# A change to a kernel

A Trainium2 kernel in Tile. Each change is traced through the code before it is run; then its result is given, and at the end why.

## The inputs

From the reference program:

~~~python
D_MODEL = 1024
BATCH = 1
SEQ = 512
DEPTH = 2
N_A_LAYERS = DEPTH // 2
N_B_LAYERS = DEPTH - N_A_LAYERS
RMS_EPS = 1e-6
RET_HEADS = D_MODEL // 256
RET_QK_DIM = D_MODEL // RET_HEADS
RET_V_DIM = 2 * D_MODEL // RET_HEADS
RET_IN_WIDTH = 6 * D_MODEL
RET_CHUNK = 128
RET_ROT_BASE = 10000.0
GN_EPS = 1e-6
ATT_HEADS = 16
ATT_HEAD_DIM = D_MODEL // ATT_HEADS
DIL_GROUPS = ((128, 1), (512, 4), (2048, 16))
N_GROUPS = 3
ATT_BLOCK = 128
ROPE_THETA = 500000.0
ROPE_DIMS = ATT_HEAD_DIM // 4
Q_WIDTH = N_GROUPS * ATT_HEADS * ATT_HEAD_DIM
D_FF = 2816
CONV_WIDTH = 3
kernel_name = "yoco_retention_dilated_attn_convffn"
_drawn_inputs = setup_inputs
def setup_inputs(seed: int = 0) -> dict:
    key = jax.random.key(seed)
    ks = jax.random.split(key, 17)
    f32 = jnp.float32
    def nrm(k, shape, fan_in):
        return jax.random.normal(k, shape, f32) * (fan_in ** -0.5)
    def gain(k, shape):
        return 1.0 + 0.02 * jax.random.normal(k, shape, f32)
    return {
        "x": jax.random.normal(ks[0], (BATCH, SEQ, D_MODEL), f32),
        "ret_w_in": nrm(ks[1], (N_A_LAYERS, D_MODEL, RET_IN_WIDTH), D_MODEL),
        "ret_w_out": nrm(ks[2], (N_A_LAYERS, RET_HEADS * RET_V_DIM, D_MODEL), RET_HEADS * RET_V_DIM),
        "ret_gn_gain": gain(ks[3], (N_A_LAYERS, RET_HEADS * RET_V_DIM)),
        "kv_norm": gain(ks[4], (D_MODEL,)),
        "att_w_kv": nrm(ks[5], (D_MODEL, 2 * Q_WIDTH), D_MODEL),
        "att_w_q": nrm(ks[6], (N_B_LAYERS, D_MODEL, Q_WIDTH), D_MODEL),
        "att_w_o": nrm(ks[7], (N_B_LAYERS, ATT_HEADS * ATT_HEAD_DIM, D_MODEL), ATT_HEADS * ATT_HEAD_DIM),
        "norm_mix_pre": gain(ks[8], (DEPTH, D_MODEL)),
        "norm_mix_post": gain(ks[9], (DEPTH, D_MODEL)),
        "norm_ffn_pre": gain(ks[10], (DEPTH, D_MODEL)),
        "norm_ffn_post": gain(ks[11], (DEPTH, D_MODEL)),
        "ffn_w_up": nrm(ks[12], (DEPTH, D_MODEL, 2 * D_FF), D_MODEL),
        "ffn_conv_w": nrm(ks[13], (DEPTH, CONV_WIDTH, D_FF), CONV_WIDTH),
        "ffn_conv_b": 0.02 * jax.random.normal(ks[14], (DEPTH, D_FF), f32),
        "ffn_w_down": nrm(ks[15], (DEPTH, D_FF, D_MODEL), D_FF),
    }
def setup_inputs(seed=0):
    import zlib
    import numpy as np
    out = dict(_drawn_inputs(seed))
    spreads = {}
    factors = {'ret_gn_gain': 2.715, 'kv_norm': 14.56, 'norm_ffn_post': 3.268, 'ffn_conv_b': 3.209}
    for name, (base, spread) in spreads.items():
        noise = np.random.default_rng([zlib.crc32(name.encode()), seed]).standard_normal(out[name].shape)
        drawn = base * np.exp(spread * noise) if base else spread * noise
        out[name] = __import__('jax').numpy.asarray(drawn.astype(out[name].dtype))
    for name, factor in factors.items():
        out[name] = (out[name] * factor).astype(out[name].dtype)
    return out
~~~

## The kernel

This version passes the check below.

~~~python
from contextlib import ExitStack
from itertools import chain
import numpy as np
import concourse.bass as bass
import concourse.tile as tile
from concourse import mybir
from concourse._compat import with_exitstack
F32 = mybir.dt.float32
F32R = mybir.dt.float32r
BF16 = mybir.dt.bfloat16
AF = mybir.ActivationFunctionType
ALU = mybir.AluOpType
PSUM = bass.MemoryType.PSUM
P = 128
SEQ = 512
D = 1024
NB = SEQ // P
KT = D // P
RET_HEADS = 4
HEADS = 16
HD = 64
FF = 2816
FT = FF // P
EPS = 1e-6
NEG = -1e30
def _tables():
    f32 = np.float32
    tok = np.arange(SEQ)
    inv = (f32(1.0) / np.power(f32(10000.0), np.linspace(0.0, 1.0, 128, dtype=f32), dtype=f32)).astype(f32)
    ang = (inv[:, None] * tok.astype(f32)[None, :]).astype(f32).astype(np.float64)
    rot = np.stack([np.cos(ang), np.sin(ang)], axis=1)
    lg = np.log((1.0 - 2.0 ** (-5.0 - np.arange(RET_HEADS))).astype(f32)).astype(f32).astype(np.float64)
    diff = tok[None, :] - tok[:P, None]
    dec = np.where(diff[None] >= 0, np.exp(np.maximum(diff, 0)[None] * lg[:, None, None]), 0.0) / 16.0
    q, k = np.arange(P)[:, None], np.arange(2 * P)[None, :]
    dist = q + P - k
    m1 = np.where((dist >= 0) & (dist <= P), 0.0, NEG)
    k = k[:, :P]
    m2 = np.where(k <= q, 0.0, NEG)
    m3 = np.where((k <= q) & (k % 4 == q % 4), 0.0, NEG)
    mask = np.concatenate([m1, m2, m3], axis=1)
    inv = np.power(f32(500000.0), -np.arange(0, 16, 2).astype(f32) / f32(16.0), dtype=f32)
    ang = (inv[:, None] * tok.astype(f32)[None, :]).astype(f32).astype(np.float64)
    rope = np.zeros((P, 2, SEQ))
    rope[:, 0] = 1.0
    for h in (0, HD):
        rope[h : h + 8, 0] = rope[h + 8 : h + 16, 0] = np.cos(ang)
        rope[h : h + 8, 1] = -np.sin(ang)
        rope[h + 8 : h + 16, 1] = np.sin(ang)
    ts = {"rot": rot, "dec": dec, "ident": np.eye(P), "mask": mask, "rope": rope}
    return {n: np.ascontiguousarray(t.astype(f32)) for n, t in ts.items()}
def _run(gen):
    for _ in gen:
        pass
def _take(gen, n):
    for _ in range(n):
        next(gen)
def _weave(gen, fill, per):
    due = 0.0
    for _ in gen:
        due += per
        while due >= 1:
            due -= 1
            next(fill, None)
@with_exitstack
def trunk(ctx: ExitStack, tc: tile.TileContext, a, out):
    nc = tc.nc
    const = ctx.enter_context(tc.tile_pool(name="const", bufs=1))
    wts = ctx.enter_context(tc.tile_pool(name="wts", bufs=1))
    norm = ctx.enter_context(tc.tile_pool(name="norm", bufs=1))
    small = ctx.enter_context(tc.tile_pool(name="small", bufs=6))
    ps = ctx.enter_context(tc.tile_pool(name="ps", bufs=2, space=PSUM))
    x = [const.tile([P, D], F32, name=f"x{b}", tag=f"x{b}") for b in range(NB)]
    m = [const.tile([P, D], F32, name=f"m{b}", tag=f"m{b}") for b in range(NB)]
    hi = const.tile([P, KT, SEQ], F32R, name="hT_hi")
    lo = const.tile([P, KT, SEQ], F32R, name="hT_lo")
    ident = const.tile([P, P], F32, name="ident")
    nc.sync.dma_start(out=x[0], in_=a["x"][0:P, :])
    nc.sync.dma_start(out=ident, in_=a["ident"])
    nhalf = const.tile([P, 1], F32, name="nhalf")
    nc.gpsimd.memset(nhalf, -0.5)
    blk = lambda b: slice(b * P, (b + 1) * P)
    half = lambda c: slice(c * 512, (c + 1) * 512)
    cols = [const.tile([P, P], F32, name=f"cols{l}", tag=f"cols{l}") for l in range(2)]
    def load_cols(l):
        rows = small.tile([P, P], F32, name="rows", tag="rows", bufs=1)
        nc.sync.dma_start(out=rows[0:66, :], in_=a["ffn_conv_w"][l].rearrange("i (f p) -> (i f) p", p=P))
        nc.sync.dma_start(out=rows[66:88, :], in_=a["ffn_conv_b"][l].rearrange("(f p) -> f p", p=P))
        n = 88
        if l == 0:
            nc.sync.dma_start(out=rows[88:104, :], in_=a["ret_gn_gain"][0].rearrange("(f p) -> f p", p=P))
            nc.sync.dma_start(out=rows[104:112, :], in_=a["kv_norm"].rearrange("(f p) -> f p", p=P))
            nc.sync.dma_start(out=rows[112:120, :], in_=a["norm_mix_pre"][1].rearrange("(f p) -> f p", p=P))
            n = 120
        pt = ps.tile([P, 512], F32, name="pt", tag="tr")
        nc.tensor.transpose(out=pt[:, 0:n], in_=rows[0:n, :], identity=ident[0:n, 0:n])
        nc.vector.tensor_copy(out=cols[l][:, 0:n], in_=pt[:, 0:n])
    def gain_rows(row):
        t = norm.tile([P, D], F32, name="gain", tag="gain", bufs=2)
        nc.sync.dma_start(out=t, in_=row.partition_broadcast(P))
        return t
    def fetch(src, gain=None):
        raw = wts.tile([P, D], F32, name="raw", tag="raw", bufs=RAW)
        dst = raw if len(src.shape) == 2 else raw.rearrange("p (k n) -> p k n", n=src.shape[2])
        nc.sync.dma_start(out=dst, in_=src)
        if gain is not None:
            nc.gpsimd.tensor_mul(out=dst, in0=dst, in1=gain.unsqueeze(2).broadcast_to(list(src.shape)))
        return raw
    def parts(raw):
        lo = wts.tile([P, D], F32R, name="wlo", tag="wlo", bufs=WB)
        hi = wts.tile([P, D], F32R, name="whi", tag="whi", bufs=WB)
        nc.scalar.copy(out=hi, in_=raw)
        nc.vector.tensor_sub(out=lo, in0=raw, in1=hi.bitcast(F32))
        return hi, lo
    def unit(src, gain=None):
        return parts(fetch(src, gain))
    RAW, WB = 3, 5
    def cols_of(w, n0, nt=1, k0=0):
        nk = D // (P * nt)
        return w[k0 : k0 + nk * P, n0 : n0 + nt * P].rearrange("(k p) n -> p k n", p=P)
    def cols_unit(w, n0, nt=1, k0=0, gain=None):
        return unit(cols_of(w, n0, nt, k0), gain)
    def split(src, hi, lo, scale=None):
        if scale is None:
            nc.scalar.copy(out=hi, in_=src)
            nc.vector.tensor_sub(out=lo, in0=src, in1=hi.bitcast(F32))
        else:
            nc.scalar.activation(hi, src, AF.Copy, scale=scale)
            nc.vector.scalar_tensor_tensor(
                out=lo, in0=src, scalar=scale, in1=hi.bitcast(F32), op0=ALU.mult, op1=ALU.subtract
            )
    def mm3(o, l, r, start, stop):
        nc.tensor.matmul(o, lhsT=l[0], rhs=r[0], start=start, stop=False)
        nc.tensor.matmul(o, lhsT=l[0], rhs=r[1], start=False, stop=False)
        nc.tensor.matmul(o, lhsT=l[1], rhs=r[0], start=False, stop=stop)
    def rstd(v, tag):
        r = small.tile([P, 1], F32, name="r_" + tag, tag="r_" + tag)
        nc.gpsimd.tensor_tensor(out=r, in0=v, in1=nhalf, op=ALU.pow)
        return r
    def squares(t, ss, c):
        junk = norm.tile([P, 512], BF16, name="junk", tag="junk", bufs=1)
        nc.scalar.activation(junk, t[:, half(c)], AF.Square, scale=D**-0.5, accum_out=ss[:, c : c + 1])
    def rms(ss):
        v = small.tile([P, 1], F32, name="v_rms", tag="v_rms")
        nc.gpsimd.tensor_scalar(
            out=v, in0=ss[:, 0:1], scalar1=ss[:, 1:2], scalar2=EPS, op0=ALU.add, op1=ALU.add
        )
        return rstd(v, "rms")
    def prenorm(b, gain):
        ss = small.tile([P, 2], F32, name="ss", tag="ss")
        for c in range(2):
            squares(x[b], ss, c)
        r = rms(ss)
        yield
        hs = []
        for c in range(2):
            h = norm.tile([P, 512], F32, name="h", tag="h", bufs=4)
            if gain is None:
                nc.vector.tensor_scalar(out=h, in0=x[b][:, half(c)], scalar1=r, scalar2=None, op0=ALU.mult)
            else:
                nc.vector.scalar_tensor_tensor(
                    out=h, in0=x[b][:, half(c)], scalar=r, in1=gain[:, half(c)], op0=ALU.mult, op1=ALU.mult
                )
            hs.append(h)
        yield
        for c in range(2):
            pt = ps.tile([P, 4, P], F32, name="pt", tag="tr")
            for j in range(4):
                nc.tensor.transpose(out=pt[:, j, :], in_=hs[c][:, blk(j)], identity=ident)
            split(pt, hi[:, c * 4 : c * 4 + 4, blk(b)], lo[:, c * 4 : c * 4 + 4, blk(b)])
    def accumulate(src, dst, first):
        if first:
            nc.scalar.copy(out=dst, in_=src)
        else:
            nc.vector.tensor_add(out=dst, in0=src, in1=dst)
    def contract(left, w, first, tag="po", after=None):
        for b in range(NB):
            for c in range(2):
                po = ps.tile([P, 512], F32, name="po", tag=tag, bufs=4 if tag == "mm" else 2)
                for j in range(len(w)):
                    mm3(po, left(j, b), (w[j][0][:, half(c)], w[j][1][:, half(c)]), j == 0, j == len(w) - 1)
                    if j < len(w) - 1:
                        yield
                accumulate(po, m[b][:, half(c)], first)
                if after is not None:
                    after(b, c)
                yield
    ordered = {mybir.EngineType.PE, mybir.EngineType.DVE, mybir.EngineType.Activation, mybir.EngineType.Pool}
    def finish(left, w, row, then, ahead=(), tag="po"):
        gain = gain_rows(row)
        ss, steps, raws, units = {}, {}, [], []
        def block(b):
            r = rs[b]
            for c in range(2):
                xs = x[b][:, half(c)]
                nc.vector.scalar_tensor_tensor(
                    out=xs, in0=m[b][:, half(c)], scalar=r, in1=xs, op0=ALU.mult, op1=ALU.add
                )
                if then is None:
                    nc.sync.dma_start(out=out[blk(b), half(c)], in_=xs)
            if then is not None:
                yield from then(b)
        rs = {}
        def after(b, c):
            if c == 0:
                ss[b] = small.tile([P, 2], F32, name="ss", tag="ss")
                steps[b] = block(b)
            mb = m[b][:, half(c)]
            squares(m[b], ss[b], c)
            nc.gpsimd.tensor_mul(out=mb, in0=mb, in1=gain[:, half(c)])
            if c == 0:
                if b >= 1:
                    next(steps[b - 1], None)
                if b >= 2:
                    next(steps[b - 2], None)
                if ahead and b in (1, 2):
                    raws.append(fetch(*ahead[b - 1]))
            else:
                rs[b] = rms(ss[b])
                if ahead and b == 1:
                    units.append(parts(raws[0]))
                if ahead and b == 2:
                    raws.append(fetch(*ahead[2]))
                if ahead and b == 3:
                    units.append(parts(raws[1]))
                if b >= 1:
                    next(steps[b - 1], None)
        _run(contract(left, w, False, tag, after))
        if ahead:
            units.append(parts(raws[2]))
        next(steps[NB - 1], None)
        def one():
            next(steps[NB - 2], None)
            units.append(unit(*ahead[3]))
            next(steps[NB - 1])
        return units, [one, lambda: next(steps[NB - 1], None)]
    def retention(pool, post, then, ahead):
        w_in, w_out = a["ret_w_in"][0], a["ret_w_out"][0]
        with pool as tmp:
            rot = tmp.tile([P, 2, SEQ], F32, name="rot", bufs=1)
            def proj_rows(n0, evac, by_block=False):
                pm = [ps.tile([P, 512], F32, name="pm", tag="mm", bufs=4) for _ in range(NB)]
                def part(u, w, b):
                    for j in range(2):
                        k = u * 2 + j
                        r = [t[:, half(j)] for t in w]
                        mm3(pm[b], (hi[:, k, blk(b)], lo[:, k, blk(b)]), r, k == 0, k == KT - 1)
                        yield
                load = lambda u: cols_unit(w_in, n0, nt=4, k0=u * 2 * P)
                if by_block:
                    w = [load(u) for u in range(4)]
                    for b in range(NB):
                        _run(prenorm(b, gpre))
                        for u in range(4):
                            yield from part(u, w[u], b)
                else:
                    for u in range(4):
                        w = load(u)
                        for b in range(NB):
                            yield from part(u, w, b)
                for b in range(NB):
                    evac(b, pm[b])
            def rotated(n0, name):
                t = tmp.tile([P, 2, SEQ], F32, name=name, tag=name, bufs=1)
                p = []
                for i in range(2):
                    pm = ps.tile([P, 512], F32, name="pm", tag="mm", bufs=4)
                    w = cols_unit(w_in, n0 + i * P)
                    for k in range(KT):
                        mm3(pm, [t[:, blk(k)] for t in w], (hi[:, k, :], lo[:, k, :]), k == 0, k == KT - 1)
                        yield
                    p.append(pm)
                u = [tmp.tile([P, SEQ], F32, name="t", tag="t", bufs=3) for _ in range(2)]
                for i in range(2):
                    nc.vector.tensor_mul(out=t[:, i, :], in0=p[i], in1=rot[:, 0, :])
                    nc.vector.tensor_mul(out=u[1 - i], in0=p[i], in1=rot[:, 1, :])
                nc.vector.tensor_sub(out=t[:, 0, :], in0=t[:, 0, :], in1=u[0])
                nc.vector.tensor_add(out=t[:, 1, :], in0=t[:, 1, :], in1=u[1])
                return t
            def project(h, res):
                g = [tmp.tile([P, 512], F32, name="g", tag="g", bufs=4) for _ in range(NB)]
                v = [[tmp.tile([P, 512], F32R, name=n, tag=n, bufs=4) for n in ("vh", "vl")] for _ in range(NB)]
                yield from proj_rows(
                    4 * D + h * 512, lambda b, p: nc.scalar.activation(g[b], p, AF.Silu), by_block=h == 0
                )
                if h == 0:
                    nc.sync.dma_start(out=rot, in_=a["rot"])
                    load_cols(0)
                    load_cols(1)
                q = yield from rotated(h * 256, "q")
                k = yield from rotated(D + h * 256, "k")
                yield from proj_rows(2 * D + h * 512, lambda b, p: split(p, *v[b]))
                res += [q, k, v, g]
            def attend(h, u_, q, k, v, g):
                tag = "po" if h < last else "mm"
                dec = tmp.tile([P, SEQ], F32, name="dec", tag="dec", bufs=1)
                nc.sync.dma_start(out=dec, in_=a["dec"][h])
                st = []
                for kb in range(NB):
                    n = SEQ - kb * P
                    s = ps.tile([P, 512], F32, name="s", tag=tag, bufs=4 if tag == "mm" else 2)
                    for j in range(2):
                        nc.tensor.matmul(
                            s[:, 0:n],
                            lhsT=k[:, j, kb * P : (kb + 1) * P],
                            rhs=q[:, j, kb * P :],
                            start=j == 0,
                            stop=j == 1,
                        )
                    t = tmp.tile([P, SEQ], F32, name="t", tag="t", bufs=3)
                    nc.vector.tensor_mul(out=t[:, 0:n], in0=s[:, 0:n], in1=dec[:, 0:n])
                    st.append([tmp.tile([P, n], F32R, name=f"s{c}{kb}", tag=f"s{c}{kb}", bufs=1) for c in "hl"])
                    split(t[:, 0:n], *st[kb])
                    yield
                if h < RET_HEADS - 1:
                    uh = tmp.tile([P, 4, SEQ], F32R, name="uh", tag="uh", bufs=1)
                    ul = tmp.tile([P, 4, SEQ], F32R, name="ul", tag="ul", bufs=1)
                else:
                    uh, ul = hi[:, 0:4, :], lo[:, 0:4, :]
                u_ += [uh, ul]
                us = []
                for b in range(NB):
                    y = ps.tile([P, 512], F32, name="y", tag=tag, bufs=4 if tag == "mm" else 2)
                    for kb in range(b + 1):
                        c = (b - kb) * P
                        mm3(y, [t[:, c : c + P] for t in st[kb]], v[kb], kb == 0, kb == b)
                    bn = small.tile([P, 6], F32, name="bn", tag="bn")
                    mv = small.tile([P, 2], F32, name="mv", tag="mv")
                    nc.vector.bn_stats(out=bn, in_=y)
                    nc.vector.bn_aggr(out=mv, in_=bn)
                    v_gn = small.tile([P, 1], F32, name="v_gn", tag="v_gn")
                    nc.vector.tensor_scalar(out=v_gn, in0=mv[:, 1:2], scalar1=EPS, scalar2=None, op0=ALU.add)
                    r = rstd(v_gn, "gn")
                    u = tmp.tile([P, 512], F32, name="u", tag="t", bufs=3)
                    nc.vector.scalar_tensor_tensor(
                        out=u, in0=y, scalar=mv[:, 0:1], in1=g[b], op0=ALU.subtract, op1=ALU.mult
                    )
                    nc.vector.tensor_scalar(out=u, in0=u, scalar1=r, scalar2=None, op0=ALU.mult)
                    us.append(u)
                    yield
                    if b > 0:
                        transposed(h, b - 1, us[b - 1], uh, ul)
                        yield
                yield
                transposed(h, NB - 1, us[NB - 1], uh, ul)
                yield
            def transposed(h, b, u, uh, ul):
                pt = ps.tile([P, 512], F32, name="pt", tag="tr")
                for j in range(4):
                    nc.tensor.transpose(out=pt[:, blk(j)], in_=u[:, blk(j)], identity=ident)
                for j in range(4):
                    gain = cols[0][:, 88 + h * 4 + j : 89 + h * 4 + j]
                    split(pt[:, blk(j)], uh[:, j, blk(b)], ul[:, j, blk(b)], gain)
            def out_weights(h):
                return [unit(w_out[(h * 4 + j) * P : (h * 4 + j + 1) * P, :]) for j in range(4)]
            def out_left(u):
                return lambda j, b: [t[:, j, blk(b)] for t in u]
            def project_out(h, u):
                yield from contract(out_left(u), out_weights(h), h == 0)
            gpre = gain_rows(a["norm_mix_pre"][0])
            for b in range(1, NB):
                nc.sync.dma_start(out=x[b], in_=a["x"][blk(b), :])
            last = RET_HEADS - 1
            cur, u = [], []
            _run(project(0, cur))
            for h in range(1, RET_HEADS):
                nxt, u = [], []
                fill = project(h, nxt)
                _weave(attend(h - 1, u, *cur), fill, 2.5)
                _run(fill)
                if h < last:
                    _run(project_out(h - 1, u))
                cur = nxt
            fill = project_out(last - 1, u)
            u = []
            _weave(attend(last, u, *cur), fill, 2)
            _run(fill)
            w = out_weights(last)
            return finish(out_left(u), w, post, then, ahead)
    def ffn_first(l):
        w_up = a["ffn_w_up"][l]
        return [(cols_of(w_up, f * P + g * FF),) for f in range(2) for g in range(2)]
    def ffn(l, pool, post, then, late, ahead=()):
        w_up, w_down = a["ffn_w_up"][l], a["ffn_w_down"][l]
        cw = lambda i, f: cols[l][:, i * FT + f : i * FT + f + 1]
        with pool as tmp:
            def up_mm(pm, w, s):
                for k in range(KT):
                    c = slice(k * P, (k + 1) * P)
                    mm3(pm[:, s], (w[0][:, c], w[1][:, c]), (hi[:, k, s], lo[:, k, s]), k == 0, k == KT - 1)
            def gated(f, pg, pv):
                t = tmp.tile([P, SEQ], F32, name="conv", tag="conv", bufs=2)
                nc.scalar.activation(t, pg, AF.Identity, bias=cw(3, f), scale=cw(2, f))
                for i in (1, 0):
                    d = 2 - i
                    nc.vector.scalar_tensor_tensor(
                        out=t[:, d:], in0=pg[:, : SEQ - d], scalar=cw(i, f), in1=t[:, d:], op0=ALU.mult, op1=ALU.add
                    )
                nc.scalar.activation(t, t, AF.Gelu_apprx_tanh)
                act = tmp.tile([P, SEQ], F32, name="act", tag="act", bufs=2)
                nc.vector.tensor_mul(out=act, in0=t, in1=pv)
                ah = tmp.tile([P, SEQ], F32R, name="ah", tag="ah", bufs=9)
                al = tmp.tile([P, SEQ], F32R, name="al", tag="al", bufs=9)
                split(act, ah, al)
                return ah, al
            def up(f):
                w = cols_unit(w_up, f * P), cols_unit(w_up, FF + f * P)
                pm = [ps.tile([P, 512], F32, name="pm", tag="mm", bufs=4) for _ in range(2)]
                for g in range(2):
                    up_mm(pm[g], w[g], slice(0, SEQ))
                return gated(f, *pm)
            def up_first(units, late):
                pm = [ps.tile([P, 512], F32, name="pm", tag="mm", bufs=4) for _ in range(4)]
                for i in range(4):
                    if i == 3:
                        late[1]()
                    up_mm(pm[i], units[i], slice(0, SEQ // 2))
                    if i == 0:
                        late[0]()
                for i in range(4):
                    up_mm(pm[i], units[i], slice(SEQ // 2, SEQ))
                return [gated(f, pm[2 * f], pm[2 * f + 1]) for f in range(2)]
            def down(fs, act):
                w = [unit(w_down[f * P : (f + 1) * P, :]) for f in fs]
                return lambda j, b: [t[:, blk(b)] for t in act[j]], w
            bounds = [0, *range(2, FT + 1, 4)]
            prev = None
            for n, (f0, f1) in enumerate(zip(bounds, bounds[1:])):
                act = up_first(*late) if n == 0 else [up(f) for f in range(f0, f1)]
                if prev is not None:
                    _run(contract(*down(*prev), n == 1))
                prev = (range(f0, f1), act)
            l, w = down(*prev)
            return finish(l, w, post, then, ahead)
    w_kv, w_q, w_o = a["att_w_kv"], a["att_w_q"][0], a["att_w_o"][0]
    g_kv, g_q = cols[0][:, 104:112], cols[0][:, 112:120]
    def att_first():
        return [
            (cols_of(w_kv, 0), g_kv),
            (cols_of(w_q, 0), g_q),
            *((cols_of(w_kv, 3 * D, 2, u * 512), g_kv[:, u * 4 : u * 4 + 4]) for u in range(2)),
        ]
    def attention(pool, post, then, late, ahead):
        def row_cols(t, rb):
            return t[:, rb * P : (rb + 1) * P] if rb < 4 else t[:, rb - 4 :: 4]
        with pool as tmp:
            rope = tmp.tile([P, 2, SEQ], F32, name="rope", bufs=1)
            nc.sync.dma_start(out=rope, in_=a["rope"])
            mask = tmp.tile([P, 512], F32, name="mask", bufs=1)
            nc.sync.dma_start(out=mask, in_=a["mask"])
            vtiles = [tmp.tile([P, 2, 192], F32, name=f"v{i}", tag=f"v{i}") for i in range(16)]
            for v in vtiles:
                nc.gpsimd.memset(v[:, :, HD : 2 * HD], 1.0)
            slots = [m[i // 2][:, half(i % 2)] for i in range(8)]
            swap = [i + 8 if i < 8 else i - 8 if i < 16 else i for i in range(32)]
            def values(qd, g, res, w=None):
                pm = [ps.tile([P, 2, 256], F32, name="pm", tag="mm", bufs=4) for _ in range(2)]
                n0 = 3 * D + g * D + qd * 256
                if w is None:
                    w = [cols_unit(w_kv, n0, nt=2, k0=u * 512, gain=g_kv[:, u * 4 : u * 4 + 4]) for u in range(2)]
                vs = []
                for rb in range(4):
                    for k in range(KT):
                        l = [row_cols(t[:, k, :], rb + (4 if g else 0)) for t in (hi, lo)]
                        r = [t[:, (k % 4) * 256 : (k % 4 + 1) * 256] for t in w[k // 4]]
                        first, end = k == 0 and rb % 2 == 0, k == KT - 1 and rb % 2 == 1
                        mm3(pm[rb // 2][:, rb % 2, :], l, r, first, end)
                        if k % 2 == 1 and k < KT - 1:
                            yield
                    if rb % 2 == 1:
                        for i in (rb - 1, rb):
                            v = vtiles[(4 + 4 * g if g else qd % 2 * 4) + i]
                            nc.scalar.copy(
                                out=v.rearrange("p h (s d) -> p h s d", s=3)[:, :, 0:3:2, :],
                                in_=pm[rb // 2][:, i % 2, :].rearrange("p (h s d) -> p h s d", h=2, s=2),
                            )
                            vs.append(v)
                    if rb == 3:
                        res.append(vs)
                    yield
            def rotated(w, n0, gain, res, halves=1, wu=None):
                pm = ps.tile([P, 512], F32, name="pm", tag="mm", bufs=4)
                if wu is None:
                    wu = cols_unit(w, n0, gain=gain)
                n = SEQ // halves
                for i in range(halves):
                    s = slice(i * n, i * n + n)
                    for k in range(KT):
                        mm3(pm[:, s], [t[:, blk(k)] for t in wu], (hi[:, k, s], lo[:, k, s]), k == 0, k == KT - 1)
                        if k < KT - 1:
                            yield
                    if i < halves - 1:
                        yield
                t = slots.pop(0)
                slots.append(t)
                u = tmp.tile([P, SEQ], F32, name="sh", tag="sh", bufs=1)
                nc.vector.stream_shuffle(out=u, in_=pm, mask=swap)
                nc.vector.tensor_mul(out=t, in0=pm, in1=rope[:, 0, :])
                nc.gpsimd.tensor_mul(out=u, in0=u, in1=rope[:, 1, :])
                nc.gpsimd.tensor_add(out=t, in0=t, in1=u)
                res.append(t)
                yield
            def keys_queries(hp, ks, qs):
                for w, gain, res in ((w_kv, g_kv, ks), (w_q, g_q, qs)):
                    for g in range(3):
                        yield from rotated(w, g * D + hp * P, gain, res)
            def heads(hp, ks, qs, vs, res):
                mst = small.tile([P, 16], F32, name="mst", tag="mst", bufs=2)
                order = [4, 5, 6, 7, 0, 1, 2, 3] if hp == HEADS // 2 - 1 else list(range(8))
                sc = {}
                for rb in range(8):
                    pm = ps.tile([P, 2, 256], F32, name="sc", tag="tr")
                    t = tmp.tile([P, 2, 256], F32, name="p", tag="p", bufs=8)
                    for h in range(2):
                        hs = slice(h * HD, (h + 1) * HD)
                        if rb < 4:
                            n = P if rb == 0 else 2 * P
                            k = ks[0][hs, rb * P + P - n : rb * P + P]
                            src, dst, mk = pm[:, h, 0:n], t[:, h, 0:n], mask[:, 2 * P - n : 2 * P]
                            nc.tensor.matmul(src, lhsT=row_cols(qs[0][hs, :], rb), rhs=k, start=True, stop=True)
                        else:
                            for g in (1, 2):
                                nc.tensor.matmul(
                                    pm[:, h, (g - 1) * P : g * P],
                                    lhsT=row_cols(qs[g][hs, :], rb),
                                    rhs=row_cols(ks[g][hs, :], rb),
                                    start=True,
                                    stop=True,
                                )
                            src, dst, mk = pm[:, h, :], t[:, h, :], mask[:, 256:512]
                        nc.vector.tensor_tensor_reduce(
                            out=dst,
                            in0=src,
                            in1=mk,
                            scale=1.0,
                            scalar=NEG,
                            op0=ALU.add,
                            op1=ALU.max,
                            accum_out=mst[:, rb * 2 + h : rb * 2 + h + 1],
                        )
                    sc[rb] = t
                    yield
                yield
                pst = [ps.tile([2, SEQ], F32, name="pst", tag="tr") for _ in range(2)]
                for rb in range(8):
                    o = row_cols(pst[rb // 4], rb)
                    nc.tensor.transpose(out=o, in_=mst[:, rb * 2 : rb * 2 + 2], identity=ident)
                mx = tmp.tile([2, SEQ], F32, name="mx", tag="rc", bufs=1)
                nc.vector.tensor_copy(out=mx, in_=pst[0])
                nc.vector.tensor_max(out=mx, in0=pst[1], in1=mx)
                yield
                yield
                pnb = ps.tile([P, 512], F32, name="pnb", tag="tr")
                for rb in range(8):
                    nc.tensor.transpose(
                        out=pnb[:, rb * 2 : rb * 2 + 2], in_=row_cols(mx, rb), identity=ident[0:2, 0:2]
                    )
                nb = small.tile([P, 16], F32, name="nb", tag="nb", bufs=2)
                nc.vector.tensor_scalar(out=nb, in0=pnb[:, 0:16], scalar1=-0.125, scalar2=None, op0=ALU.mult)
                yield
                yield
                po = [ps.tile([P, SEQ], F32, name="po", tag="po") for _ in range(2)]
                def weights(i, rb):
                    n = 128 if rb == 0 else 256
                    for h in range(2):
                        c = rb * 2 + h
                        nc.scalar.activation(
                            sc[rb][:, h, 0:n], sc[rb][:, h, 0:n], AF.Exp, bias=nb[:, c : c + 1], scale=0.125
                        )
                    kbs = [1] if rb == 0 else [0, 1]
                    pt = ps.tile([P, 2, 2, P], F32, name="pt", tag="tr")
                    for h in range(2):
                        for kb in kbs:
                            c = 0 if rb == 0 else kb * P
                            nc.tensor.transpose(out=pt[:, h, kb, :], in_=sc[rb][:, h, c : c + P], identity=ident)
                    pT = tmp.tile([P, 2, 2, P], F32, name="pT", tag="pT", bufs=2)
                    s = slice(kbs[0], 2)
                    if i % 2:
                        nc.scalar.copy(out=pT[:, :, s, :], in_=pt[:, :, s, :])
                    else:
                        nc.vector.tensor_copy(out=pT[:, :, s, :], in_=pt[:, :, s, :])
                    return pT, kbs
                def apply(i, rb, pT, kbs):
                    for h in range(2):
                        for kb in kbs:
                            v = vs[0][rb - 1 + kb] if rb < 4 else vs[1 + kb][rb - 4]
                            nc.tensor.matmul(
                                row_cols(po[h], rb),
                                lhsT=v[:, hp % 2, h * HD : h * HD + P],
                                rhs=pT[:, h, kb, :],
                                start=i == 0 and kb == kbs[0],
                                stop=i == 7 and kb == 1,
                            )
                prev = None
                for i, rb in enumerate(order):
                    w = weights(i, rb)
                    if prev is not None:
                        apply(*prev)
                    prev = (i, rb, *w)
                    yield
                apply(*prev)
                o = tmp.tile([P, SEQ], F32, name="o", tag="o", bufs=8)
                rc = tmp.tile([P, SEQ], F32, name="rc", tag="rc", bufs=1)
                for h in range(2):
                    s, d = slice(h * HD, h * HD + HD), slice(HD - h * HD, 2 * HD - h * HD)
                    nc.scalar.copy(out=rc[s, :], in_=po[h][d, :])
                for c in range(4):
                    nc.vector.reciprocal(out=rc[:, blk(c)], in_=rc[:, blk(c)])
                    for h in range(2):
                        s = slice(h * HD, h * HD + HD)
                        nc.vector.tensor_mul(out=o[s, blk(c)], in0=po[h][s, blk(c)], in1=rc[s, blk(c)])
                res.append(o)
                yield
            def outputs(c):
                js = range(c * 4, c * 4 + 4)
                w = [unit(w_o[blk(j), :]) for j in js]
                for j in js:
                    split(o[j], hi[:, j, :], lo[:, j, :])
                return lambda j, b: [t[:, c * 4 + j, blk(b)] for t in (hi, lo)], w
            def first_outputs():
                yield from contract(*outputs(0), True, tag="mm")
            last = HEADS // 2 - 1
            vs, kq, o = [[] for _ in range(4)], [([], []) for _ in range(last + 1)], []
            units, late = late
            ka = rotated(w_kv, 0, g_kv, kq[0][0], 2, units[0])
            qa = rotated(w_q, 0, g_q, kq[0][1], 2, units[1])
            _take(ka, 8)
            late[0]()
            _take(qa, 8)
            va = values(0, 0, vs[0], units[2:])
            _take(va, 4)
            late[1]()
            for gen, n in ((va, 4), (ka, 8), (qa, 8), (va, 8)):
                _take(gen, n)
            for g in (1, 2):
                _run(rotated(w_kv, g * D, g_kv, kq[0][0]))
                _run(rotated(w_q, g * D, g_q, kq[0][1]))
            wo = first_outputs()
            for hp in range(last + 1):
                att = heads(hp, *kq[hp], vs[hp // 2], o)
                if hp == last:
                    _weave(att, wo, 1)
                    _run(wo)
                    break
                fill = [keys_queries(hp + 1, *kq[hp + 1])]
                if hp % 2 == 0:
                    fill = [values(hp // 2, g, vs[hp // 2]) for g in (1, 2)] + fill
                elif hp < last:
                    fill.append(values(hp // 2 + 1, 0, vs[hp // 2 + 1]))
                fill = chain(*fill)
                _weave(att, fill, 3.6 if hp % 2 == 0 else 2.9)
                _run(fill)
                if hp == last - 1:
                    for _ in range(6):
                        next(wo)
            l, w = outputs(1)
            return finish(l, w, post, then, ahead, "mm")
    def pool(name, side):
        return tc.tile_pool(name=name, bufs=1, side=side, reuse_waits="tile")
    def pre(row):
        g = []
        def run(b):
            if not g:
                g.append(gain_rows(row))
            return prenorm(b, g[0])
        return run
    mix, ffn_ = a["norm_mix_post"], a["norm_ffn_post"]
    late = retention(pool("ret", "left"), mix[0], pre(a["norm_ffn_pre"][0]), ffn_first(0))
    late = ffn(0, pool("ffn0", "right"), ffn_[0], lambda b: prenorm(b, None), late, att_first())
    late = attention(pool("att", "left"), mix[1], pre(a["norm_ffn_pre"][1]), late, ffn_first(1))
    ffn(1, pool("ffn1", "right"), ffn_[1], None, late)
_INS = [
    "x",
    "ret_w_in",
    "ret_w_out",
    "ret_gn_gain",
    "kv_norm",
    "att_w_kv",
    "att_w_q",
    "att_w_o",
    "norm_mix_pre",
    "norm_mix_post",
    "norm_ffn_pre",
    "norm_ffn_post",
    "ffn_w_up",
    "ffn_conv_w",
    "ffn_conv_b",
    "ffn_w_down",
]
def kernel(**inputs):
    import concourse.bacc as bacc
    from concourse.bass_utils import run_bass_kernel_spmd
    nc = bacc.Bacc("TRN2", target_bir_lowering=False, num_devices=1)
    arrays, aps = {}, {}
    def add(name, t):
        arrays[f"in_{name}"] = t
        aps[name] = nc.dram_tensor(f"in_{name}", t.shape, mybir.dt.from_np(t.dtype), kind="ExternalInput").ap()
    for name in _INS:
        t = np.ascontiguousarray(inputs[name])
        add(name, t[0] if name == "x" else t)
    for name, t in _tables().items():
        add(name, t)
    out = nc.dram_tensor("out_0", (SEQ, D), F32, kind="ExternalOutput").ap()
    with tile.TileContext(nc) as tc:
        trunk(tc, aps, out)
    r = run_bass_kernel_spmd(nc, [arrays], core_ids=[0])
    return r.results[0]["out_0"].reshape(1, SEQ, D)
~~~

## The check

Each version is built for the chip and then run in the instruction-level simulator with its race detector on. The run must end, and the outputs must be finite and agree with the reference within bounds. A version can fail by a data race, a semaphore race, a deadlock, NaN or inf, wrong values, a read of memory that it has not written, or a refusal by the build. The simulator fills memory that was never written with NaN and refuses most reads of bytes that still belong to an earlier tile. Tile gives a tile its slot at its first write; tiles of one tag take their slots in the order in which the code first writes them, while other ready work may be reordered; a deadlock over slots is found when the kernel is built. The race detector takes semaphore waits and drains, with what follows from them, as order. Queue order serves between TensorE's matmuls and transposes, except in the row-tile case below; on another engine it does not order a compute instruction's write after an earlier compute instruction's read, whatever the distance. It also counts as data races, when nothing orders them, two engines on one PSUM bank and 32-partition quadrant, reads included; two matmuls from different row tiles of one tiling mode into one bank and quadrant; and two Pool instructions in which different Q7 cores both read or both write the same 16 partitions, the cores being counted from each operand's start partition. A wait on an engine's compute instruction covers its earlier compute instructions. Most reads of SBUF or PSUM bytes last written under another tensor's name are refused, padding included.

## Change 1, to the kernel above

~~~diff
--- before.py
+++ after.py
@@ -68,7 +68,7 @@
     const = ctx.enter_context(tc.tile_pool(name="const", bufs=1))
     wts = ctx.enter_context(tc.tile_pool(name="wts", bufs=1))
     norm = ctx.enter_context(tc.tile_pool(name="norm", bufs=1))
-    small = ctx.enter_context(tc.tile_pool(name="small", bufs=6))
+    small = ctx.enter_context(tc.tile_pool(name="small", bufs=5))
     ps = ctx.enter_context(tc.tile_pool(name="ps", bufs=2, space=PSUM))
     x = [const.tile([P, D], F32, name=f"x{b}", tag=f"x{b}") for b in range(NB)]
     m = [const.tile([P, D], F32, name=f"m{b}", tag=f"m{b}") for b in range(NB)]
@@ -81,9 +81,9 @@
     nc.gpsimd.memset(nhalf, -0.5)
     blk = lambda b: slice(b * P, (b + 1) * P)
     half = lambda c: slice(c * 512, (c + 1) * 512)
-    cols = [const.tile([P, P], F32, name=f"cols{l}", tag=f"cols{l}") for l in range(2)]
+    cols = [const.tile([P, 120 - 32 * l], F32, name=f"cols{l}", tag=f"cols{l}") for l in range(2)]
     def load_cols(l):
-        rows = small.tile([P, P], F32, name="rows", tag="rows", bufs=1)
+        rows = wts.tile([P, D], F32, name="raw", tag="raw", bufs=RAW)[:, 0:P]
         nc.sync.dma_start(out=rows[0:66, :], in_=a["ffn_conv_w"][l].rearrange("i (f p) -> (i f) p", p=P))
         nc.sync.dma_start(out=rows[66:88, :], in_=a["ffn_conv_b"][l].rearrange("(f p) -> f p", p=P))
         n = 88
@@ -99,22 +99,29 @@
         t = norm.tile([P, D], F32, name="gain", tag="gain", bufs=2)
         nc.sync.dma_start(out=t, in_=row.partition_broadcast(P))
         return t
-    def fetch(src, gain=None):
-        raw = wts.tile([P, D], F32, name="raw", tag="raw", bufs=RAW)
+    def fetch(src, gain=None, pool=None):
+        if pool:
+            raw = pool.tile([P, D], F32, name="raw", tag="xraw", bufs=1)
+        else:
+            raw = wts.tile([P, D], F32, name="raw", tag="raw", bufs=RAW)
         dst = raw if len(src.shape) == 2 else raw.rearrange("p (k n) -> p k n", n=src.shape[2])
         nc.sync.dma_start(out=dst, in_=src)
         if gain is not None:
             nc.gpsimd.tensor_mul(out=dst, in0=dst, in1=gain.unsqueeze(2).broadcast_to(list(src.shape)))
         return raw
-    def parts(raw):
-        lo = wts.tile([P, D], F32R, name="wlo", tag="wlo", bufs=WB)
-        hi = wts.tile([P, D], F32R, name="whi", tag="whi", bufs=WB)
+    def parts(raw, pool=None):
+        lo, hi = (
+            pool.tile([P, D], F32R, name=n, tag="x" + n, bufs=3)
+            if pool
+            else wts.tile([P, D], F32R, name=n, tag=n, bufs=WB)
+            for n in ("wlo", "whi")
+        )
         nc.scalar.copy(out=hi, in_=raw)
         nc.vector.tensor_sub(out=lo, in0=raw, in1=hi.bitcast(F32))
         return hi, lo
-    def unit(src, gain=None):
-        return parts(fetch(src, gain))
-    RAW, WB = 3, 5
+    def unit(src, gain=None, pool=None):
+        return parts(fetch(src, gain), pool)
+    RAW, WB, HB = 3, 5, 5
     def cols_of(w, n0, nt=1, k0=0):
         nk = D // (P * nt)
         return w[k0 : k0 + nk * P, n0 : n0 + nt * P].rearrange("(k p) n -> p k n", p=P)
@@ -154,7 +161,7 @@
         yield
         hs = []
         for c in range(2):
-            h = norm.tile([P, 512], F32, name="h", tag="h", bufs=4)
+            h = norm.tile([P, 512], F32, name="h", tag="h", bufs=HB)
             if gain is None:
                 nc.vector.tensor_scalar(out=h, in0=x[b][:, half(c)], scalar1=r, scalar2=None, op0=ALU.mult)
             else:
@@ -185,16 +192,19 @@
                 if after is not None:
                     after(b, c)
                 yield
-    ordered = {mybir.EngineType.PE, mybir.EngineType.DVE, mybir.EngineType.Activation, mybir.EngineType.Pool}
-    def finish(left, w, row, then, ahead=(), tag="po"):
+    E = mybir.EngineType
+    F4=1
+    EP = 0, 1, 2, 3
+    ORD = {E.DVE, E.Pool}
+    def finish(left, w, row, then, ahead=(), tag="po", early=None):
         gain = gain_rows(row)
-        ss, steps, raws, units = {}, {}, [], []
+        ss, steps, mg, raws, units = {}, {}, {}, [], []
         def block(b):
             r = rs[b]
             for c in range(2):
                 xs = x[b][:, half(c)]
                 nc.vector.scalar_tensor_tensor(
-                    out=xs, in0=m[b][:, half(c)], scalar=r, in1=xs, op0=ALU.mult, op1=ALU.add
+                    out=xs, in0=mg[b][c], scalar=r, in1=xs, op0=ALU.mult, op1=ALU.add
                 )
                 if then is None:
                     nc.sync.dma_start(out=out[blk(b), half(c)], in_=xs)
@@ -204,34 +214,44 @@
         def after(b, c):
             if c == 0:
                 ss[b] = small.tile([P, 2], F32, name="ss", tag="ss")
-                steps[b] = block(b)
-            mb = m[b][:, half(c)]
+                steps[b], mg[b] = block(b), []
+            mg[b].append(norm.tile([P, 512], F32, name="h", tag="h", bufs=HB))
             squares(m[b], ss[b], c)
-            nc.gpsimd.tensor_mul(out=mb, in0=mb, in1=gain[:, half(c)])
+            nc.gpsimd.tensor_mul(out=mg[b][c], in0=m[b][:, half(c)], in1=gain[:, half(c)])
+            if early and ahead:
+                t = 2 * b + c
+                if t in EP:
+                    units.append(parts(raws[len(units)]))
             if c == 0:
                 if b >= 1:
                     next(steps[b - 1], None)
                 if b >= 2:
                     next(steps[b - 2], None)
-                if ahead and b in (1, 2):
-                    raws.append(fetch(*ahead[b - 1]))
             else:
                 rs[b] = rms(ss[b])
-                if ahead and b == 1:
+                if ahead and not early and b == 1:
                     units.append(parts(raws[0]))
-                if ahead and b == 2:
-                    raws.append(fetch(*ahead[2]))
-                if ahead and b == 3:
+                if ahead and not early and b == F4:
+                    raws.append(fetch(*ahead[3]))
+                if ahead and not early and b == 3:
                     units.append(parts(raws[1]))
                 if b >= 1:
                     next(steps[b - 1], None)
-        _run(contract(left, w, False, tag, after))
-        if ahead:
-            units.append(parts(raws[2]))
-        next(steps[NB - 1], None)
+        with tc.manual_schedule(engines=ORD):
+            if early:
+                raws += [fetch(*u) for u in ahead[:3]]
+                if ahead:
+                    raws.append(fetch(*ahead[3], pool=early))
+            else:
+                raws += [fetch(*u) for u in ahead[:3]]
+            _run(contract(left, w, False, tag, after))
+            if ahead and not early:
+                units.append(parts(raws[2]))
+            next(steps[NB - 1], None)
         def one():
             next(steps[NB - 2], None)
-            units.append(unit(*ahead[3]))
+            if not early:
+                units.append(parts(raws[3]))
             next(steps[NB - 1])
         return units, [one, lambda: next(steps[NB - 1], None)]
     def retention(pool, post, then, ahead):
@@ -399,8 +419,8 @@
                 nc.scalar.activation(t, t, AF.Gelu_apprx_tanh)
                 act = tmp.tile([P, SEQ], F32, name="act", tag="act", bufs=2)
                 nc.vector.tensor_mul(out=act, in0=t, in1=pv)
-                ah = tmp.tile([P, SEQ], F32R, name="ah", tag="ah", bufs=9)
-                al = tmp.tile([P, SEQ], F32R, name="al", tag="al", bufs=9)
+                ah = tmp.tile([P, SEQ], F32R, name="ah", tag="ah", bufs=8)
+                al = tmp.tile([P, SEQ], F32R, name="al", tag="al", bufs=8)
                 split(act, ah, al)
                 return ah, al
             def up(f):
@@ -411,17 +431,18 @@
                 return gated(f, *pm)
             def up_first(units, late):
                 pm = [ps.tile([P, 512], F32, name="pm", tag="mm", bufs=4) for _ in range(4)]
-                for i in range(4):
-                    if i == 3:
-                        late[1]()
-                    up_mm(pm[i], units[i], slice(0, SEQ // 2))
-                    if i == 0:
-                        late[0]()
+                with tc.manual_schedule(engines=ORD):
+                    for i in range(4):
+                        if i == 3:
+                            late[1]()
+                        up_mm(pm[i], units[i], slice(0, SEQ // 2))
+                        if i == 0:
+                            late[0]()
                 for i in range(4):
                     up_mm(pm[i], units[i], slice(SEQ // 2, SEQ))
                 return [gated(f, pm[2 * f], pm[2 * f + 1]) for f in range(2)]
-            def down(fs, act):
-                w = [unit(w_down[f * P : (f + 1) * P, :]) for f in fs]
+            def down(fs, act, pool=None):
+                w = [unit(w_down[f * P : (f + 1) * P, :], pool=pool if i < 3 else None) for i, f in enumerate(fs)]
                 return lambda j, b: [t[:, blk(b)] for t in act[j]], w
             bounds = [0, *range(2, FT + 1, 4)]
             prev = None
@@ -430,8 +451,8 @@
                 if prev is not None:
                     _run(contract(*down(*prev), n == 1))
                 prev = (range(f0, f1), act)
-            l, w = down(*prev)
-            return finish(l, w, post, then, ahead)
+            l, w = down(*prev, tmp)
+            return finish(l, w, post, then, ahead, early=tmp)
     w_kv, w_q, w_o = a["att_w_kv"], a["att_w_q"][0], a["att_w_o"][0]
     g_kv, g_q = cols[0][:, 104:112], cols[0][:, 112:120]
     def att_first():
@@ -509,28 +530,22 @@
                 order = [4, 5, 6, 7, 0, 1, 2, 3] if hp == HEADS // 2 - 1 else list(range(8))
                 sc = {}
                 for rb in range(8):
-                    pm = ps.tile([P, 2, 256], F32, name="sc", tag="tr")
+                    pm = [ps.tile([P, 512], F32, name="sc", tag=tag, bufs=n) for tag, n in (("tr", 2), ("mm", 4))]
                     t = tmp.tile([P, 2, 256], F32, name="p", tag="p", bufs=8)
+                    n = P if rb == 0 else 2 * P
+                    mk = mask[:, 2 * P - n : 2 * P] if rb < 4 else mask[:, 2 * P :]
+                    for g in [0] if rb < 4 else [1, 2]:
+                        for h in range(2):
+                            hs = slice(h * HD, (h + 1) * HD)
+                            q, k = row_cols(qs[g][hs, :], rb), row_cols(ks[g][hs, :], rb)
+                            c = slice(0, n) if g == 0 else blk(g - 1)
+                            if g == 0:
+                                k = ks[0][hs, rb * P + P - n : rb * P + P]
+                            nc.tensor.matmul(pm[h][:, c], lhsT=q, rhs=k, start=True, stop=True)
                     for h in range(2):
-                        hs = slice(h * HD, (h + 1) * HD)
-                        if rb < 4:
-                            n = P if rb == 0 else 2 * P
-                            k = ks[0][hs, rb * P + P - n : rb * P + P]
-                            src, dst, mk = pm[:, h, 0:n], t[:, h, 0:n], mask[:, 2 * P - n : 2 * P]
-                            nc.tensor.matmul(src, lhsT=row_cols(qs[0][hs, :], rb), rhs=k, start=True, stop=True)
-                        else:
-                            for g in (1, 2):
-                                nc.tensor.matmul(
-                                    pm[:, h, (g - 1) * P : g * P],
-                                    lhsT=row_cols(qs[g][hs, :], rb),
-                                    rhs=row_cols(ks[g][hs, :], rb),
-                                    start=True,
-                                    stop=True,
-                                )
-                            src, dst, mk = pm[:, h, :], t[:, h, :], mask[:, 256:512]
                         nc.vector.tensor_tensor_reduce(
-                            out=dst,
-                            in0=src,
+                            out=t[:, h, 0:n],
+                            in0=pm[h][:, 0:n],
                             in1=mk,
                             scale=1.0,
                             scalar=NEG,
@@ -624,12 +639,13 @@
             units, late = late
             ka = rotated(w_kv, 0, g_kv, kq[0][0], 2, units[0])
             qa = rotated(w_q, 0, g_q, kq[0][1], 2, units[1])
-            _take(ka, 8)
-            late[0]()
-            _take(qa, 8)
-            va = values(0, 0, vs[0], units[2:])
-            _take(va, 4)
-            late[1]()
+            with tc.manual_schedule(engines=ORD):
+                _take(ka, 8)
+                late[0]()
+                _take(qa, 8)
+                va = values(0, 0, vs[0], units[2:])
+                _take(va, 4)
+                late[1]()
             for gen, n in ((va, 4), (ka, 8), (qa, 8), (va, 8)):
                 _take(gen, n)
             for g in (1, 2):
~~~

### Trace

1. The diff, in order.
   - Pool `small` goes from 6 to 5 bufs.
   - `cols` become 120 and 88 columns wide. `rows` moves to tag `raw` of `wts`.
   - `fetch`, `parts` and `unit` gain a pool option with tags `xraw` (1), `xwlo` and `xwhi` (3 each). Tag `h` gets `HB` = 5.
   - `finish` writes the gained product into `mg` tiles of tag `h`, fetches `ahead` sooner, and sits in `tc.manual_schedule` over DVE and Pool.
   - `ah` and `al` go from 9 to 8. `up_first` gets a manual region. The last `down` uses `tmp`, and `finish` gets `early=tmp`.
   - In `heads`, scores use one `tr` bank and one `mm` bank. The first part of attention gets a manual region.

2. `small` at 5. `ss[b]` stays open from `after(b,0)` to `after(b,1)`, with one `prenorm` `ss` beside it, so 2 are live. `r_rms` holds `rs[b]` and one `prenorm` value. `bn`, `mv` and `v_gn` are consumed in the same trip of `attend`. Five suffices.

3. `cols`. The widest write is `cols[0][:, 0:120]`, and `cols[1]` gets `0:88`. Reads: `cw(3, 21)` is column 87, the gain slice ends at 104, and `g_q` is 112:120. All are inside and written before use. `rows` is filled on rows 0:66, 66:88 and, for l = 0, 88:120, over columns 0:128. The transpose reads `rows[0:n, :]`, exactly those bytes and under name `raw`. The slot frees after the transpose, and later `raw` fetches come later in program order.

4. Space, in bytes per partition with 32-byte padding.
   - const: 4·4096·2 + 2·16384 + 512 + 32 + 480 + 352 = 66912.
   - wts: 12288 + 2·20480 = 53248.
   - norm: 1024 + 10240 + 8192 = 19456.
   - small: 7·32·5 + 256 = 1376.
   - Sum: 140992.
   - att: rope 4096, mask 2048, v 24576, sh 2048, p 16384, rc 2048, pT 4096, o 16384 = 71680. Total 212672.
   - ret: rot 4096, g 8192, vh and vl 16384, q and k 8192, t 6144, dec 2048, s tiles 10240, uh and ul 16384 = 71680. Total 212672.
   - ffn: conv 4096, act 4096, ah and al 32768, xraw 4096, xwlo and xwhi 24576 = 69632. Total 210624.

   The Trainium skill's SBUF page gives 224 KiB less 16 KiB of scratch, which is 212992. The tightest total leaves at most 320 bytes. It fits, narrowly.

5. PSUM tags stay at tr 2, mm 4, po 2, so 8 banks. `sc` asks `("tr", 2), ("mm", 4)`, matching the existing counts.

6. Tag `h` in `finish`: can five slots block? The trips are as follows.
   - `after(0,*)` writes mg00 and mg01.
   - `after(1,0)` writes mg10, then block 0 reads mg00 and mg01, freeing them.
   - `after(1,1)` writes mg11, then h0a and h0b: four live.
   - `after(2,0)` writes mg20: five live. Block 1 then frees mg10 and mg11, and the transposes free h0.
   - `after(2,1)` writes mg21, h1a and h1b. With mg20 that is four.
   - `after(3,0)` makes five again, then frees mg20, mg21 and h1.
   - `after(3,1)` ends with mg30, mg31, h2a and h2b. The next step frees mg30 and mg31, and `one` frees h2 before h3 is written.

   The maximum is 5 and every release needed is earlier in program order. The count meets the slots exactly.

7. Is the in-order DVE and Pool list a cycle? At `after(1,0)` Pool runs the mg10 multiply and then the `prenorm` `rms`, which waits on ACT squares and block 0's DVE writes. DVE runs `accumulate`, then block 0 (waiting on Pool's mg00, mg01 and `rs[0]`), then the next `accumulate`. Each waits only on earlier program text. PE and ACT stay free. With slots also released by earlier text, no cycle forms.

8. `units` and `wts` slots, early case. The last `down` covers f = 18..21: units 0 to 2 take `xwlo` and `xwhi`, the fourth takes one `wlo` and `whi`. At t = 0..3, `parts(raws[len(units)])` takes four more: 1 + 4 = 5 = `WB`. The raws are three in `raw` and one in `xraw`. In `ffn(1)`, `ahead` is empty, so both `early and ahead` and the fetches are skipped.

9. Non-early case. Four output units plus `parts(raws[0])` at b = 1 fill five. The fourth fetch at `F4` = 1 comes after `raws[0]` is parted. `parts(raws[1])` is at `after(3,1)`, following the last matmuls of `contract`, so its sixth request waits on earlier PE work only. `one` appends `parts(raws[3])` before `units[3]` is used.

10. The generator expression in `parts` yields two tiles in the order lo, hi, and names `wlo` and `whi` are kept. The `pool` parameters shadow the later helper function.

11. `ah` and `al` at 8. While group n is produced (4), the previous group (at most 4) awaits `down`. That is eight, and group n+1 follows the contract which frees group n-1. The first group holds only 2.

12. Scores. `h` = 0 uses partitions 0:64 and `h` = 1 uses 64:128, so they are different row tiles. The skill's PSUM page says two row tiles writing one bank and quadrant collide. Here `pm[0]` is a `tr` bank and `pm[1]` an `mm` bank, so the removed DVE wait between heads is not needed. For rb ≥ 4 the order is (g1,h0), (g1,h1), (g2,h0), (g2,h1). Each bank sees one row tile only, at columns 0:128 then 128:256. The second `start=True` clears bits, not data. Reads take 0:n: 128 for rb = 0, else 256, all written. Masks are 128:256, 0:256 and 256:512, as before. One input is in PSUM and one in SBUF, which is legal for DVE.

13. `mm` pressure in `_weave`: `values` holds 2 banks, `rotated` or `wo` holds 1, and they run in a chain, so with a score bank the count is at most 3 of 4. A reused bank waits for its DVE or ACT reader through the tile's release.

14. `mg` operands. Pool reads `m` and `gain` in SBUF and writes SBUF on partitions 0:128, so cores keep their own 16. DVE reads `mg` with `xs` in the same quadrant. Slot reuse across Pool, DVE and PE is tracked by Tile's releases. The result equals the former in-place product, and `m` is left for later overwriting by `slots`, a tracked write after Pool's read. In the last `finish` the DMA reads `xs` after DVE's write.

15. Weighing: no fault follows from the lines. The riskiest new access is Pool's first write of mg20 to tag `h`, taking the fifth slot, closed by `HB` = 5 and by block 0 reading `mg[0]` at `after(1,0)`. The next risk is the narrow margin in the `ret` and `att` phases. How `manual_schedule` works inside is not printed. The forecast is a pass.

Verdict before the run: it passes the check (chance of passing: 83 in 100).

### Result

The version passed the check.

## Why change 1 passed

A near version failed with a data race:

~~~text
PsumBankConflict: PSUM bank conflict (core 0): PE WRITE(sc_6325) and the earlier PE WRITE(sc_6325) both use PSUM bank 4, partitions 0-31, and nothing orders them: the earlier instruction is PE instruction #3819 and engine PE is only synchronized with PE instructions through #3722. PSUM collision: two Tensor Engine matmuls from different row tiles (stationary operands at SBUF partitions 0 and 64, tiling mode 64x128) write the same PSUM bank quadrant (partitions 0-127 and 0-127) without ordering. The PE array runs different row tiles of one tiling mode concurrently; on trn2 this is NRT error 1004 (PSUM_COLLISION) at 4 or more fp32 columns per matmul and silently wrong sums at 1-2 columns.
[cut]
~~~

From that version to this one (the hunks that bear on the fault; 11 others are left out):

~~~diff
--- before.py
+++ after.py
@@ -107,14 +110,17 @@
             nc.gpsimd.tensor_mul(out=dst, in0=dst, in1=gain.unsqueeze(2).broadcast_to(list(src.shape)))
         return raw
-    def parts(raw):
-        lo = wts.tile([P, D], F32R, name="wlo", tag="wlo", bufs=WB)
-        hi = wts.tile([P, D], F32R, name="whi", tag="whi", bufs=WB)
+    def parts(raw, pool=None):
+        lo, hi = (
+            pool.tile([P, D], F32R, name=n, tag="x" + n, bufs=3)
+            if pool
+            else wts.tile([P, D], F32R, name=n, tag=n, bufs=WB)
+            for n in ("wlo", "whi")
+        )
         nc.scalar.copy(out=hi, in_=raw)
         nc.vector.tensor_sub(out=lo, in0=raw, in1=hi.bitcast(F32))
         return hi, lo
-    def unit(src, gain=None):
-        return parts(fetch(src, gain))
-    RAW, WB = 3, 5
-    SCM = ()
+    def unit(src, gain=None, pool=None):
+        return parts(fetch(src, gain), pool)
+    RAW, WB, HB = 3, 5, 5
     def cols_of(w, n0, nt=1, k0=0):
         nk = D // (P * nt)
@@ -514,28 +531,20 @@
                 sc = {}
                 for rb in range(8):
-                    tg = "mm" if rb in SCM else "tr"
-                    pm = ps.tile([P, 2, 256], F32, name="sc", tag=tg, bufs=4 if tg == "mm" else 2)
+                    pm = [ps.tile([P, 512], F32, name="sc", tag=tag, bufs=n) for tag, n in (("tr", 2), ("mm", 4))]
                     t = tmp.tile([P, 2, 256], F32, name="p", tag="p", bufs=8)
                     n = P if rb == 0 else 2 * P
                     mk = mask[:, 2 * P - n : 2 * P] if rb < 4 else mask[:, 2 * P :]
-                    for h in range(2):
-                        hs = slice(h * HD, (h + 1) * HD)
-                        if rb < 4:
-                            k = ks[0][hs, rb * P + P - n : rb * P + P]
-                            q = row_cols(qs[0][hs, :], rb)
-                            nc.tensor.matmul(pm[:, h, 0:n], lhsT=q, rhs=k, start=True, stop=True)
-                        else:
-                            for g in (1, 2):
-                                nc.tensor.matmul(
-                                    pm[:, h, (g - 1) * P : g * P],
-                                    lhsT=row_cols(qs[g][hs, :], rb),
-                                    rhs=row_cols(ks[g][hs, :], rb),
-                                    start=True,
-                                    stop=True,
-                                )
+                    for g in [0] if rb < 4 else [1, 2]:
+                        for h in range(2):
+                            hs = slice(h * HD, (h + 1) * HD)
+                            q, k = row_cols(qs[g][hs, :], rb), row_cols(ks[g][hs, :], rb)
+                            c = slice(0, n) if g == 0 else blk(g - 1)
+                            if g == 0:
+                                k = ks[0][hs, rb * P + P - n : rb * P + P]
+                            nc.tensor.matmul(pm[h][:, c], lhsT=q, rhs=k, start=True, stop=True)
                     for h in range(2):
                         nc.vector.tensor_tensor_reduce(
                             out=t[:, h, 0:n],
-                            in0=pm[:, h, 0:n],
+                            in0=pm[h][:, 0:n],
                             in1=mk,
                             scale=1.0,
~~~

The easiest place to break is the score loop in `heads`. The change removes what kept the two heads apart. In the kernel before it, `tensor_tensor_reduce` stood inside `for h in range(2)`. Head 1's matmul into the shared `sc` tile therefore came after a DVE read of that bank, and that read waited on head 0's matmul.

The new code issues both heads' matmuls before any reduce. `hs = slice(h * HD, (h + 1) * HD)` puts the operands at SBUF partitions 0 and 64, which are different row tiles. The line that keeps this right is `pm = [ps.tile([P, 512], F32, name="sc", tag=tag, bufs=n) for tag, n in (("tr", 2), ("mm", 4))]`, with the output `pm[h][:, c]`. Each head has its own bank, and g = 1 and g = 2 of one head come from the same row tile.

The near version also issued both heads before the reduces. It used one tile, `pm[:, h, ...]`, and `SCM = ()` sent every `rb` to tag `tr`. Its message names two PE writes of the same `sc_6325`, bank 4, from partitions 0 and 64 in mode 64x128, with nothing ordering them. It does not say which `rb`.

The rule is in the message and in the Trainium skill's PSUM page: queue order does not separate matmuls from different row tiles of one tiling mode that write one PSUM bank and quadrant.

The trace in hindsight. Step 12 decided it: it named the two row tiles, the lost DVE wait and the separate `tr` and `mm` banks. The recount agrees: 212672 bytes for both `ret` and `att`, 210624 for ffn, at most 320 bytes left of about 208 KiB, and at most five live `h` tiles. Step 15 ranked the fifth `h` slot as the riskiest access, while the near run points to step 12's place.

Steps 7 and 15 rested on the unprinted inside of `manual_schedule`. The pass settles for the build and simulator that the ordered DVE and Pool work does not deadlock, that the space fits, and that the four `mm` banks suffice; it does not test step 13's count of three. A run on the chip is not run.

To carry over. When a change issues matmuls with stationary operands at SBUF partitions 0 and 64 back to back, with the reading engine's step moved after both, check that each row tile writes its own PSUM bank.
